# A change to a kernel

A Trainium2 kernel in Tile. Each change is traced through the code before it is run; then its result is given, and at the end why.

## The inputs

From the reference program:

~~~python
D_MODEL = 1024
BATCH = 1
SEQ = 128
DEPTH = 1
DEC_BATCH = 1
DEC_SEQ = 1024
PAST_LEN = 256
GRID_W = 64
EPS = 1e-6
A_HEADS = 4
A_HEAD_DIM = 128
A_WIDTH = A_HEADS * A_HEAD_DIM
CHUNK = 128
MLA_HEADS = 4
QK_NOPE = 128
QK_ROPE = 64
V_HEAD = 128
B_WIDTH = MLA_HEADS * V_HEAD
Q_RANK = 256
KV_RANK = 128
AXIS_PAIRS = QK_ROPE // 4
ROPE_THETA = 10000.0
Q_BLOCK = 128
ATTN_SCALE = 1.0 / math.sqrt(QK_NOPE + QK_ROPE)
IN_WIDTHS = (A_WIDTH, A_WIDTH, A_WIDTH, Q_RANK, KV_RANK, QK_ROPE, B_WIDTH)
IN_WIDTH = 3 * A_WIDTH + Q_RANK + KV_RANK + QK_ROPE + B_WIDTH
MIX_WIDTH = A_WIDTH + B_WIDTH
kernel_name = 'hymba_chunkmlp_mla_diffusion_step'
_drawn_inputs = setup_inputs
def setup_inputs(seed: int = 0) -> dict:
    key = jax.random.key(seed)
    ks = jax.random.split(key, 20)
    def nrm(k, shape, scale=1.0):
        return jax.random.normal(k, shape, jnp.float32) * scale
    return {
        'x_prompt': nrm(ks[0], (BATCH, SEQ, D_MODEL)),
        'x_sample': nrm(ks[1], (DEC_BATCH, DEC_SEQ, D_MODEL)),
        'cache_ckv': nrm(ks[2], (DEC_BATCH, DEPTH, PAST_LEN, KV_RANK)),
        'cache_krope': nrm(ks[3], (DEC_BATCH, DEPTH, PAST_LEN, QK_ROPE)),
        'c': nrm(ks[4], (DEC_BATCH, D_MODEL)),
        'c_ctx': nrm(ks[5], (D_MODEL,)),
        'norm_g': 1.0 + nrm(ks[6], (DEPTH, D_MODEL), 0.02),
        'w_ada': nrm(ks[7], (DEPTH, D_MODEL, 3 * D_MODEL), D_MODEL ** -0.5),
        'b_ada': nrm(ks[8], (DEPTH, 3 * D_MODEL), 0.01),
        'w_in': nrm(ks[9], (DEPTH, D_MODEL, IN_WIDTH), D_MODEL ** -0.5),
        'w_s': nrm(ks[10], (DEPTH, A_HEADS, CHUNK, CHUNK), CHUNK ** -0.5),
        'b_s': nrm(ks[11], (DEPTH, A_HEADS, CHUNK), 0.02),
        'g_v': 1.0 + nrm(ks[12], (DEPTH, A_HEADS, A_HEAD_DIM), 0.02),
        'q_norm_g': 1.0 + nrm(ks[13], (DEPTH, Q_RANK), 0.02),
        'w_uq': nrm(ks[14], (DEPTH, Q_RANK, MLA_HEADS * (QK_NOPE + QK_ROPE)), Q_RANK ** -0.5),
        'kv_norm_g': 1.0 + nrm(ks[15], (DEPTH, KV_RANK), 0.02),
        'w_ukv': nrm(ks[16], (DEPTH, KV_RANK, MLA_HEADS * (QK_NOPE + V_HEAD)), KV_RANK ** -0.5),
        'w_o': nrm(ks[17], (DEPTH, MIX_WIDTH, D_MODEL), MIX_WIDTH ** -0.5),
        'final_g': 1.0 + nrm(ks[18], (D_MODEL,), 0.02),
    }
def setup_inputs(seed=0):
    import zlib
    import numpy as np
    out = dict(_drawn_inputs(seed))
    spreads = {}
    factors = {'cache_ckv': 7.759,
     'cache_krope': 8.0,
     'norm_g': 3.154,
     'b_ada': 5.478,
     'b_s': 65.832,
     'g_v': 73.047,
     'q_norm_g': 23.493,
     'kv_norm_g': 22.283,
     'final_g': 23.186}
    for name, (base, spread) in spreads.items():
        noise = np.random.default_rng([zlib.crc32(name.encode()), seed]).standard_normal(out[name].shape)
        drawn = base * np.exp(spread * noise) if base else spread * noise
        out[name] = __import__('jax').numpy.asarray(drawn.astype(out[name].dtype))
    for name, factor in factors.items():
        out[name] = (out[name] * factor).astype(out[name].dtype)
    return out
~~~

## The kernel

This version passes the check below. Parts that the changes do not touch are left out, as marked.

~~~python
import math
from contextlib import ExitStack
import concourse.bass as bass
import concourse.tile as tile
from concourse import mybir
from concourse.masks import make_identity
from concourse._compat import with_exitstack
F32 = mybir.dt.float32
F32R = mybir.dt.float32r
BF16 = mybir.dt.bfloat16
I32 = mybir.dt.int32
AF = mybir.ActivationFunctionType
ALU = mybir.AluOpType
AX = mybir.AxisListType
PSUM = bass.MemoryType.PSUM
P = 128
NT = 9
NS = 8
# ... lines 19 to 80 left out
def tile_hymba_step(ctx: ExitStack, tc: tile.TileContext, I, O):
    nc = tc.nc
    V, S, G, T = nc.vector, nc.scalar, nc.gpsimd, nc.tensor
    def opened(name, bufs=1, space=None, side=None):
        kw = dict(name=name, bufs=bufs, reuse_waits="tile")
        if space is not None:
            kw["space"] = space
        if side is not None:
            kw["side"] = side
        cm = tc.tile_pool(**kw)
        return cm, cm.__enter__()
    def closed(cm):
        cm.__exit__(None, None, None)
# ... lines 94 to 137 left out
    waiting = []
    def later(dt, fn):
        waiting.append((now[0] + dt, fn))
        waiting.sort(key=lambda w: w[0])
# ... lines 142 to 161 left out
    def need(*keys):
        at_ = now[0]
        while waiting and not made.issuperset(keys):
            due, fn = waiting.pop(0)
            now[0] = due
            fn()
        now[0] = at_
        assert made.issuperset(keys), keys
# ... lines 170 to 173 left out
    def merged(a, b):
        ta, tb = sum(x for x, _ in a) or 1.0, sum(x for x, _ in b) or 1.0
        ia = ib = 0
        da = db = 0.0
        while ia < len(a) or ib < len(b):
            if ib >= len(b) or (ia < len(a) and da / ta <= db / tb):
                da += a[ia][0]
                run(a[ia])
                ia += 1
            else:
                db += b[ib][0]
                run(b[ib])
                ib += 1
    c_pc, pc = opened("pc", side="right")
    c_mx, mx = opened("mx", side="right")
    c_mc, mc = opened("mc", side="right")
    c_sm, sm = opened("sm", bufs=2, side="right")
    c_pt, pst = opened("pst", bufs=2, space=PSUM)
    c_pa, psa = opened("psa", bufs=6, space=PSUM)
# ... lines 193 to 205 left out
    at = pc.tile([P, 8, 2, 2], F32, tag="at", name="at")
    gbias = pc.tile([P, 8], F32, tag="gbias", name="gbias")
    V.scalar_tensor_tensor(gbias, badaT[:, :, 1], 1.0, normg, op0=ALU.add, op1=ALU.mult)
    c_gd, gd = opened("gd", space=bass.MemoryType.DRAM)
# ... lines 210 to 214 left out
    c_ht, ht = opened("ht", side="left")
    c_w1, w1 = opened("w1", side="left")
    c_va, va = opened("va", side="left")
    c_vb, vb = opened("vb", side="left")
# ... lines 219 to 229 left out
    def slot(i, name, shape, dt=F32):
# ... lines 231 to 502 left out
    def rsqrt_steps(key, pool, ssq, n, width, tag, prio, deps, before=None):
# ... lines 504 to 610 left out
    def open_left(*names):
        for n in names:
            opened_as[n], pools[n] = opened(n, side="left")
    def close_left(*names):
        for n in names:
            closed(opened_as.pop(n))
# ... lines 617 to 708 left out
        before = [f"{p}_{n - 1}" for p in ("p5", "p6", "p7", "p3")] if n else ["tp22", "tp22", "tp32", "tp32"]
# ... lines 710 to 843 left out
    def all_channels():
        def spare():
            closed(c_vb)
# ... lines 847 to 850 left out
        def mix_b():
            close_left("vg")
            opened_as["mb"], mb = opened("mb", side="right")
# ... lines 854 to 899 left out
    closed(c_va)
    c_zp, zp = opened("zp", side="right")
# ... lines 902 to 1012 left out
    def q_nope(g, h):
        need(*[("cq", t) for t in range(3 * g, 3 * g + 3)])
# ... lines 1015 to 1021 left out
    def q_rope(t):
        need(("cq", t))
# ... lines 1024 to 1051 left out
    def q_rope_T(t):
        need(("r", t))
# ... lines 1054 to 1078 left out
    def keys(t0, n, kind):
        need(*[("k", t0 + i) for i in range(n)])
# ... lines 1081 to 1088 left out
    def last_keys():
        need(("k", NS))
# ... lines 1091 to 1117 left out
    if True:
# ... lines 1119 to 1121 left out
        for t in range(NT):
# ... lines 1123 to 1139 left out
            merged([(0.62, lambda t=t, k=k: z_chunk(t, k)) for k in range(NK)], beside)
        closed(c_w1)
        c_kv, kv = opened("kv", side="left")
# ... lines 1143 to 1148 left out
        c_ra, ra = opened("ra", side="left")
# ... lines 1150 to 1176 left out
    closed(c_zp)
    closed(c_pa)
    c_at, ap_ = opened("at", side="right")
    c_po, pso = opened("pso", bufs=1, space=PSUM)
    c_ps, pss = opened("pss", bufs=2, space=PSUM)
# ... lines 1182 to 1185 left out
    def softmax(t, h, lat_, con_):
# ... lines 1187 to 1189 left out
        rs = sm.tile([P, 1], F32, tag="rs", name=f"rs{t}{h}", bufs=3)
        e = ap_.tile([P, 1280], F32, tag="e", name=f"e{t}{h}", bufs=6)
        es[t, h] = e
        def start():
            V.tensor_reduce(m[:, 0:1], lat_, axis=AX.X, op=ALU.max)
        def shift():
            V.tensor_reduce(m[:, 1:2], con_, axis=AX.X, op=ALU.max)
            if units or t < 2 or (t, h) == (NS - 1, 3):
                V.tensor_reduce(nb, m, axis=AX.X, op=ALU.max)
                V.tensor_scalar(nb, nb, nscl[:, t : t + 1], None, op0=ALU.mult)
            else:
                V.scalar_tensor_tensor(nb, m[:, 0:1], m[:, 1:2], nscl[:, t : t + 1], op0=ALU.max, op1=ALU.mult)
            apart = t > 0
            later(1.2 if apart else 0.6, lambda: exp(0))
            later(2.3 if apart else 0.6, lambda: exp(1))
            later(3.9 if apart else 3.1 if t == 0 else 2.5, divide)
            later(1.3, lambda: spare_lo(1))
        def exp(i):
            src, sl = ((con_, slice(1024, 1280)), (lat_, slice(0, 1024)))[i]
            S.activation(e[:, sl], src, AF.Exp, bias=nb, scale=scl[:, t : t + 1], accum_out=su[:, i : i + 1])
        def divide():
            V.tensor_tensor(rs, su[:, 0:1], su[:, 1:2], op=ALU.add)
            V.reciprocal(rs, rs)
            G.tensor_scalar(e, e, rs, 0.0, op0=ALU.mult, op1=ALU.add)
            made.add(("e", t, h))
            spare_hi(1 if his and his[0] in heavy else 2)
            spare_lo(2)
            if units and units[0][0] in traw:
                n_ = 1
                paced[0] += 1
                for i in range(n_):
                    unit_of[0](*units.pop(0), 2.2 * i)
        return start, shift
    def logits(ps, qs, sl):
        qh_, ql_, qr_ = qs
        T.matmul(ps, qh_, kch[:, sl], start=True, stop=False)
        T.matmul(ps, qh_, kcl[:, sl], start=False, stop=False)
        T.matmul(ps, ql_, kch[:, sl], start=False, stop=False)
        T.matmul(ps, qr_, krh[:, sl], start=False, stop=False)
        T.matmul(ps, qr_, krl[:, sl], start=False, stop=True)
    def score_steps(t, h):
        g, j = t // 3, t % 3
        sl = slice(j * P, (j + 1) * P)
        a, b = qnh[g][:, h, sl], qnl[g][:, h, sl]
        unrot = qr[g][:, 1, h, sl]
        c_ = s2[:, h % 2, :]
        rot = qr[g][:, 0, h, sl]
        cell = {}
        def lat(half):
            if half == 0:
                cell["s"] = pss.tile([P, 2, 512], F32, tag="s1", name=f"s1{t}{h}", bufs=2)
            logits(cell["s"][:, half, :], (a, b, rot), slice(half * 512, half * 512 + 512))
            if half == 1:
                cell["start"], cell["shift"] = softmax(t, h, cell["s"].rearrange("p a c -> p (a c)"), c_)
                later(1.2, cell["start"])
        def con():
            logits(c_, (a, b, unrot), slice(CTX0, CTX0 + 256))
            later(0.95 if t else 0.7, cell["shift"])
        return [(1.08, lambda: lat(0)), (1.08, lambda: lat(1)), (0.55, con)]
    otile = {}
    def value_steps(t, pr):
        kts = list(range(8)) + [9, 10]
        n = len(kts)
        ns = n // 2
        pts = {}
        hs = (2 * pr, 2 * pr + 1)
        def cols(i):
            return (2 * i, 2 * i + 1)
        def tr(i):
            need(*[("e", t, h) for h in hs])
            ps = pst.tile([P, 512], F32, tag="t", name=f"pT{t}{pr}_{i}")
            w = 0
            for c in cols(i):
                for h in hs:
                    T.transpose(ps[:, w : w + P], es[t, h][:, c * P : (c + 1) * P], ident)
                    w += P
            ph = ap_.tile([P, 512], F32R, tag="ph", name=f"ph{t}{pr}_{i}", bufs=4)
            pl = ap_.tile([P, 512], F32R, tag="pl", name=f"pl{t}{pr}_{i}", bufs=4)
            later(0.5, lambda: S.copy(ph[:, :w], ps[:, :w]))
            def low():
# ... lines 1270 to 1276 stand in the diff
        def av(i):
            need(("p", t, pr, i))
            if i == 0 and pr == 0:
                otile[t] = pso.tile([P, 512], F32, tag="o", name=f"o{t}")
            o = otile[t][:, pr * 256 : pr * 256 + 256]
            ph, pl = pts[i]
            for x, c in enumerate(cols(i)):
                kt, sl = kts[c], slice(x * 256, x * 256 + 256)
                T.matmul(o, vh[:, kt, :], ph[:, sl], start=c == 0, stop=False)
                T.matmul(o, vh[:, kt, :], pl[:, sl], start=False, stop=False)
                T.matmul(o, vl[:, kt, :], ph[:, sl], start=False, stop=c == n - 1)
        cell = {}
        def fin1():
            cell["os"] = ap_.tile([P, 256], F32, tag="os", name=f"os{t}{pr}", bufs=2)
            def out():
                S.copy(cell["os"], otile[t][:, pr * 256 : pr * 256 + 256])
                made.add(("o", t, pr))
            later(0.1, out)
        def fin2():
            need(("o", t, pr))
            ps = pst.tile([P, 512], F32, tag="t", name=f"at{t}{pr}")
            for x, h in enumerate(hs):
                T.matmul(ps[:, x * P : (x + 1) * P], wuv[:, h, :], cell["os"][:, x * P : (x + 1) * P], start=True, stop=True)
            d = mixB[:, hs[0] : hs[1] + 1, t * P : (t + 1) * P]
            later(0.6, lambda: V.tensor_tensor(d, d, ps[:, :256].rearrange("p (h c) -> p h c", h=2), op=ALU.mult))
        return ns, tr, av, fin1, fin2
    woh, wol = {}, {}
    flat = []
    whole = [area[g].rearrange("p a c -> p (a c)") for g in range(3)]
    for cols in whole:
        flat.append([cols[:, n * 1024 : (n + 1) * 1024] for n in range(6)])
    his, los, rank, heavy = [], [], {}, set()
    def split_job(hi, lo, key):
        def low():
            lo()
            made.add(key)
        def high():
            hi()
            later(1.6, lambda: los.append(low))
        rank[high] = 0 if key[0] == "w" else 1
        at_ = sum(1 for fn in his if rank.get(fn, 1) <= rank[high])
        his.insert(at_, high)
    def spare_hi(n):
        for _ in range(min(n, len(his))):
            his.pop(0)()
    def spare_lo(n):
        for _ in range(min(n, len(los))):
            los.pop(0)()
    loads = []
    raw_free = ["wor", "ml"]
    def wo_piece(k, hi, lo):
        woh[k], wol[k] = hi, lo
        loads.append((k, hi, lo))
        next_load()
    def next_load():
        if not loads or (loads[0][0] < 5 and not raw_free):
            return
        k, hi, lo = loads.pop(0)
        if k < 5:
            tag = raw_free.pop(0)
            r = wo.tile([P, 1024], F32, tag=tag, name=f"wor{k}", bufs=2 if tag == "ml" else 1)
        else:
            r = ap_.tile([P, 1280], F32, tag="e", name=f"wor{k}", bufs=6)[:, :1024]
        nc.sync.dma_start(r, I["w_o"][k])
        def low(c_):
            lo_of(lo[:, c_], r[:, c_], hi[:, c_])
            if c_.start and k < 5:
                raw_free.append(tag)
                next_load()
        def ready():
            for i in range(2):
                c_ = slice(i * 512, i * 512 + 512)
                split_job(lambda c_=c_: pool_copy(hi[:, c_], r[:, c_]), lambda c_=c_: low(c_), ("w", k, i))
        later(3.5, ready)
        next_load()
    def wo_need(k):
        while not made.issuperset((("w", k, 0), ("w", k, 1))):
            if los:
                spare_lo(1)
            elif waiting:
# ... lines 1357 to 1360 left out
            else:
                spare_hi(1)
    LEAD = 2
    def own_steps():
# ... lines 1365 to 1389 left out
        def tr():
            need("e8")
# ... lines 1392 to 1401 left out
        def av():
            need("p8")
# ... lines 1404 to 1412 left out
        def up():
            need("o8")
# ... lines 1415 to 1420 left out
    heads = [(t, h) for t in range(NS) for h in range(4)]
    pairs = [(t, p_) for t in range(NS) for p_ in range(2)]
# ... lines 1423 to 1437 left out
    def value_stream(pair, drain=False):
        it = value_steps(*pair)
        steps = []
        for i in range(it[0]):
            steps.append((0.44, lambda i=i: it[1](i)))
            items.append((it, i, i == it[0] - 1))
            advance(steps)
        if drain:
            advance(steps, drain=True)
        return steps
    with tc.manual_schedule(engines=engines):
# ... lines 1449 to 1461 left out
        slots = {}
# ... lines 1463 to 1502 left out
        def need_lo(key):
            while key not in made:
# ... lines 1505 to 1511 left out
                else:
                    spare_hi(1)
# ... lines 1514 to 1533 left out
                store(i, 1, half)
                if i and u + 2 < 8:
                    t_load(u + 2)
                if i and u == 7:
                    open_wo()
            if part == 0:
                sub(G, b11, b12, b11)
                sub(G, b12, b22, b12)
                return
            sub(G, b22, b22, b11)
            sub(G, b21, b21, b22)
            for dt, fn, i in ((3.2, high, 0), (4.6, low, 0), (5.0, high, 1), (6.4, low, 1)):
                later(dt + more, lambda fn=fn, i=i: fn(i))
        def open_wo():
            nonlocal c_wo, wo
            closed(c_tp)
            c_wo, wo = opened("wo", side="left")
            for k in range(2):
                wo_piece(k, *flat[0][2 * k : 2 * k + 2])
        def t_pieces(m, k, hold, wide=512):
            rows = hold.rearrange("p (a c) -> p a c", c=wide)[:, :, wide - 512 :]
            n = rows.shape[1] // 2
            for i in range(n):
                th[m, k + i], tl[m, k + i] = rows[:, 2 * i], rows[:, 2 * i + 1]
            G.dma_start(rows, tdram[m - 1, :, k : k + n].rearrange("p k s c -> p (k s) c"))
        def three(ps, a, b, start, stop):
            (ah, al), (bh, bl) = a, b
            T.matmul(ps, ah, bh, start=start, stop=False)
            T.matmul(ps, ah, bl, start=False, stop=False)
            T.matmul(ps, al, bh, start=False, stop=stop)
        def right(m, k):
            if m == "B11":
                wo_need(k)
                return woh[k][:, 0:512], wol[k][:, 0:512]
            if m == "B21":
                wo_need(k + 4)
                return woh[k + 4][:, 0:512], wol[k + 4][:, 0:512]
            if m == "B22":
                return woh[k + 4][:, 512:1024], wol[k + 4][:, 512:1024]
            return th[int(m[1]), k], tl[int(m[1]), k]
        def product(q, ps, c0=0, c1=512, ks=range(4)):
            if q < 3:
                while ("blk", q) not in made:
                    spare_hi(1) if not los and his else need_lo(("blk", q))
                need(("blk", q))
            blk = ring(q)
            for k in ks:
                bh, bl = right(queue[q][2], k)
                three(ps[:, c0:c1], (blk[:, 0, k, :], blk[:, 1, k, :]), (bh[:, c0:c1], bl[:, c0:c1]), k == 0, k == 3)
        def out_terms(t, ps, c0, c1, ks):
            for k in ks:
                wo_need(k)
                a, b = mh[t][:, k, :], ml[t][:, k, :]
                T.matmul(ps, a, woh[k][:, c0:c1], start=k == 0, stop=False)
                T.matmul(ps, a, wol[k][:, c0:c1], start=False, stop=False)
                T.matmul(ps, b, woh[k][:, c0:c1], start=False, stop=k == NK - 1)
        own = own_steps()
        first = [s_ for i in range(LEAD) for s_ in score_steps(*heads[i])]
        merged(first[:4] + own[:1] + [(0.45, lambda: q_rope_T(7))] + first[4:], [])
        for c in range(len(pairs)):
            sc = [s_ for i in (2 * c + LEAD, 2 * c + LEAD + 1) if i < len(heads) for s_ in score_steps(*heads[i])]
            if c == 0:
                sc = sc[:3] + own[1:2] + sc[3:5] + own[2:3] + sc[5:]
            if not sc:
                break
            if c == 1:
                vs = value_stream(pairs[0])
                merged(sc[:2] + own[3:] + vs[:1] + sc[2:3] + vs[1:2] + sc[3:5], [])
                merged(vs[2:], sc[5:])
            else:
                merged(sc, value_stream(pairs[c - 1]) if c > 0 else [])
            if 2 * c + LEAD + 1 == 5:
                closed(c_ra)
                c_tp, tp = opened("tp", side="left")
                for u in range(2):
                    t_load(u)
                units += [(u, part) for u in range(8) for part in range(2)]
                unit_of.append(t_unit)
            if 2 * c + LEAD + 1 == 27:
                first_jobs()
# ... lines 1614 to 1626 stand in the diff
            xr[t] = ep.tile([P, 1024], F32, tag="xr", name=f"xr{t}", bufs=4)
            (nc.scalar if t in (0, 1) else nc.sync).dma_start(xr[t], I["x"][t])
        def plain(k):
            out_terms(8, wps[8], 512, 1024, [k])
            if k == 3:
                later(0.6, lambda: [t_pieces(3, 2 * n, whole[n][:, 0:4096], 1024) for n in range(2)])
        early = [(0.65, lambda k=k: plain(k)) for k in range(4)]
        early += [(0.65, lambda k=k: product(0, first_banks[0], ks=[k])) for k in range(4)]
        for k in range(3):
            early.append((0.65, lambda k=k: plain(4 + k)))
            early.append((0.65, lambda k=k: product(1, first_banks[1], ks=[k])))
# ... lines 1638 to 1645 stand in the diff
    closed(c_at)
    c_ep, ep = opened("ep", side="right")
    final = ExitStack()
    final.enter_context(tc.manual_schedule(engines=engines))
    spare_hi(len(his))
    while los:
        spare_lo(1)
    def place(name, w, dt=F32R):
        return ep.tile([P, w], dt, tag=name, name=name)
    t4 = [place("t4", 2048)]
    t1h, t1a = place("t1h", 512), place("t1a", 2048)
    gate0, fg = place("gate0", 1024, F32), place("fg", 1024, F32)
    t1c, t1l = place("t1c", 1024), place("t1l", 512)
    t4 += [kv.tile([P, 1024], F32R, tag=n, name=f"{n}t") for n in ("vh", "vl")]
    th[1, 3], tl[1, 3] = t1h, t1l
    gate, ssq = {}, {}
    plan = Plan()
    plan.free.update(T=0.0, V=0.5, S=0.5, G=0.0, D=0.0)
    plan.resources.update(w=1, raw=2)
    step = plan.add
    L, R = slice(0, 512), slice(512, 1024)
    def on_v(key, fn, deps, prio, cost=0.64, **kw):
        step(key, "V", cost, fn, deps, prio, lag=0.12, **kw)
    def on_s(key, fn, deps, prio, cost=0.6, **kw):
        step(key, "S", cost, fn, deps, prio, lag=0.15, **kw)
    def on_g(key, fn, deps, prio, cost=1.42, **kw):
        step(key, "G", cost, fn, deps, prio, lag=0.15, **kw)
    fetched = [None]
    def fetch(key, fn, deps=(), cost=1.35, lag=1.8):
        last_ = [fetched[0]] if fetched[0] else []
        step(key, "D", cost, fn, [*deps, *last_], 0, lag=lag)
        fetched[0] = "|" + key
    def load_gate():
        gate[0] = gate0
        nc.sync.dma_start(gate[0], gdram[0:1, :].broadcast_to([P, 1024]))
    own = {}
    def load_own(i, dma):
        t_ = own[i] = ep.tile([P, 1024], F32, tag="xr", name=f"own{i}", bufs=4)
        dma(t_[:, 0:512], gdram[1:2, 512 * i : 512 * i + 512].broadcast_to([P, 512]))
        dma(t_[:, 512:1024], I["x"][8][:, 512 * i : 512 * i + 512])
    fetch("gate0", load_gate, lag=4.5)
    fetch("T10", lambda: t_pieces(1, 0, t1a), cost=2.7)
    fetch("T12", lambda: t_pieces(1, 2, t1c))
    fetch("T1h", lambda: G.dma_start(t1h, tdram[0, :, 3, 0, :]), cost=0.7)
    fetch("T40", lambda: t_pieces(4, 0, t4[0]), cost=2.7)
    fetch("T1l", lambda: G.dma_start(t1l, tdram[0, :, 3, 1, :]), cost=0.7)
    for k in (2, 3):
        fetch(f"T4{k}", lambda k=k: t_pieces(4, k, t4[k - 1]))
    fetch("own1", lambda: load_own(1, nc.scalar.dma_start))
    for t in (0, 1):
        fetch(f"x{t}", lambda t=t: load_xr(t))
    fetch("fg", lambda: nc.scalar.dma_start(fg, I["final_g"].broadcast_to([P, 1024])))
    smalls = pso.tile([P, 512], F32, tag="o", name="smalls")
    used = [0]
    def small(n):
        c = used[0]
        used[0] += n
        return smalls[:, c : c + n]
    groups = {t: g for g in ((8,), (0, 1), (2, 3), (4, 5), (6,), (7,)) for t in g}
    def square(t, j, junk, c, deps, prio=3.0, src=None):
        g = groups[t]
        def go():
            if g not in ssq:
                ssq[g] = sm.tile([P, 4], F32, tag="fss" if t < 8 else "f8", name=f"fss{t}", bufs=3 if t < 8 else 1)
            i = len(g) * j + g.index(t)
            S.activation(junk(), src() if src else xr[t][:, c], AF.Square, accum_out=ssq[g][:, i : i + 1])
        on_s(f"sq{t}.{j}", go, deps, prio)
    def sums(g, out, prio):
        t, w = g[0], len(g)
        one = small(w)
        on_s(f"n{t}c", lambda: S.copy(one, ssq[g][:, 0:w]), [f"sq{u}.0" for u in g], prio, 0.2)
        on_v(f"n{t}", lambda: V.tensor_tensor(out, one, ssq[g][:, w : 2 * w], op=ALU.add), [f"n{t}c", *(f"sq{u}.1" for u in g)], prio, 0.16)
    def norm(g, prio):
        t, w = g[0], len(g)
        fs, fv, ft, fw = (small(w) for _ in range(4))
        r = lambda: ssq[g][:, 0:w]
        sums(g, fs, prio)
        prev = [f"n{t}"]
        on_s(f"n{t}r", lambda: S.activation(ft, fs, AF.Sqrt, bias=epsb, scale=1.0 / 1024.0), prev, 0.5, 0.3)
        on_v(f"n{t}v", lambda: V.tensor_scalar(fv, fs, -0.5 / 1024.0, -0.5 * EPS, op0=ALU.mult, op1=ALU.add), prev, prio, 0.16)
# ... lines 1726 to 1781 left out
    def pair(n):
# ... lines 1783 to 1792 left out
        def bank(name):
            banks[name] = psw.tile([P, 512], F32, tag="w", name=f"{name}_{n}")
# ... lines 1795 to 1858 left out
    def finish_left():
# ... lines 1860 to 1868 left out
        def left(j):
            cell[j] = psw.tile([P, 512], F32, tag="w", name=f"left{j}")
            if j == 0:
                cell["junk"] = psw.tile([P, 512], F32, tag="w", name="junk")
# ... lines 1873 to 1915 left out
    closed(c_ep)
    closed(c_wo)
    closed(c_kv)
    closed(c_ht)
    closed(c_pw)
    closed(c_po)
    closed(c_pt)
    closed(opened_as["mb"])
    closed(c_sm)
    closed(c_mc)
    closed(c_mx)
    closed(c_pc)
    closed(c_gd)
# ... lines 1929 to 1985 left out
    I = {k: nc.dram_tensor(f"in_{k}", v.shape, mybir.dt.from_np(v.dtype), kind="ExternalInput").ap() for k, v in lay.items()}
# ... lines 1987 to 1997 left out
~~~

## The check

Each version is built for the chip and then run in the instruction-level simulator with its race detector on. The run must end, and the outputs must be finite and agree with the reference within bounds. A version can fail by a data race, a semaphore race, a deadlock, NaN or inf, wrong values, a read of memory that it has not written, or a refusal by the build. The simulator fills memory that was never written with NaN and refuses most reads of bytes that still belong to an earlier tile. Tile gives a tile its slot at its first write; tiles of one tag take their slots in the order in which the code first writes them, while other ready work may be reordered; a deadlock over slots is found when the kernel is built. The race detector takes semaphore waits and drains, with what follows from them, as order. Queue order serves between TensorE's matmuls and transposes, except in the row-tile case below; on another engine it does not order a compute instruction's write after an earlier compute instruction's read, whatever the distance. It also counts as data races, when nothing orders them, two engines on one PSUM bank and 32-partition quadrant, reads included; two matmuls from different row tiles of one tiling mode into one bank and quadrant; and two Pool instructions in which different Q7 cores both read or both write the same 16 partitions, the cores being counted from each operand's start partition. A wait on an engine's compute instruction covers its earlier compute instructions. Most reads of SBUF or PSUM bytes last written under another tensor's name are refused, padding included.

## Change 1, to the kernel above

~~~diff
--- before.py
+++ after.py
@@ -1270,7 +1270,7 @@
                 lo_of(pl[:, :w], ps[:, :w], ph[:, :w])
                 made.add(("p", t, pr, i))
                 if tail:
-                    spare_hi(1)
+                    spare_hi(2)
                     spare_lo(1)
             later(1.15, low)
             pts[i] = (ph, pl)
@@ -1614,13 +1614,15 @@
             if 2 * c + LEAD + 1 == 23:
                 for k in range(3):
                     wo_piece(2 + k, *flat[1][2 * k : 2 * k + 2])
-        need(*[("e", *h) for h in heads[-2:]])
-        closed(c_ps)
-        c_pw, psw = opened("psw", bufs=5, space=PSUM)
         tail.append(1)
         for k, tags in ((5, ("kch", "kcl")), (6, ("krh", "krl"))):
             wo_piece(k, *[kv.tile([P, 1024], F32R, tag=n, name=f"{n}{k}") for n in tags])
         wo_piece(7, *flat[2][0:2])
+        vs = value_stream(pairs[-2])
+        merged(vs[:3], [])
+        need(*[("e", *h) for h in heads[-2:]])
+        closed(c_ps)
+        c_pw, psw = opened("psw", bufs=5, space=PSUM)
         wps[8] = psw.tile([P, 512], F32, tag="w", name="w8")
         first_banks = [psw.tile([P, 512], F32, tag="w", name=f"f{i}") for i in range(3)]
         def load_xr(t):
@@ -1638,8 +1640,6 @@
         early += [(0.65, lambda k=k: product(2, first_banks[2], ks=[k])) for k in range(3)]
         later(0.5, lambda: early_split(2))
         later(2.0, lambda: [t_pieces(2, 2 * n, whole[2][:, 2048 * n + 2048 : 2048 * n + 4096]) for n in range(2)])
-        vs = value_stream(pairs[-2])
-        merged(vs[:3], [])
         merged(vs[3:], early[:10])
         merged(value_stream(pairs[-1], drain=True), early[10:])
         catch_up(1e9)
~~~

### Trace

1. The hunks.
- Hunk 1: in `low` of `value_steps.tr`, `spare_hi(1)` becomes `spare_hi(2)` under `if tail`. It touches the list `his` (among its jobs, Pool copies of `w_o` halves, which read tag `e` and write `kch` and `krh`).
- Hunk 2: `need(("e",7,2),("e",7,3))`, `closed(c_ps)` and the opening of `psw` move below `tail.append(1)`, the three `wo_piece` calls and `merged(vs[:3], [])`. It touches tag `e` (6 slots), PSUM pools `pss`, `psw`, `pst`.
- Hunk 3: `vs = value_stream(pairs[-2])` and `merged(vs[:3], [])` leave their old place after the two `later` calls.

2. The loop's end. There are 32 heads and 16 pairs. Trip c=0 scores heads 2 and 3, and c=7 scores 16 and 17. Trip c=14 scores heads 30 and 31 = (7,2), (7,3), merged with `value_stream(pairs[13])` = (6,1). Trip c=15 breaks. `softmax(7,3)` is called in `lat(1)`, so its `e` tile() call is traced inside the loop. Its first write is `exp(0)`, reached through `con`, `later(0.95, shift)`, `later(1.2, exp(0))`: about 2.15 units after the last score step. `con` is the last entry of `sc`, at 4.87 of 5.42 units (0.90), so at most one short value step follows it. `exp(0)` of (7,3) is therefore still in `waiting` when the loop ends.

3. Write order of tag `e`. `wo_piece(5..7)` calls `next_load`, which for k >= 5 takes `ap_.tile(..., tag="e", bufs=6)` and at once traces `nc.sync.dma_start(r, I["w_o"][k])`. If `loads` still held a k < 5 entry without a free raw tag, these loads would be delayed. Pieces 2 to 4 were queued at trip c=10, four trips earlier, with `spare_hi` called in every `divide`.
- Before: e(7,0), e(7,1), e(7,2), e(7,3), wor5, wor6, wor7, because `need` returned only after both `divide` calls.
- After: wor5, wor6, wor7 are written before e(7,3). For (7,2), `con` is the third of six score steps; its `exp(0)` falls due about 2.15 units after that step starts, at the end of the loop, so it lands just before or just after the loads.

4. Slot count. The tiles are e(6,2), e(6,3), e(7,0), e(7,1), e(7,2), e(7,3) and three `wor`. Five `tr` steps of (6,1) are all traced in trip 14, so e(6,2) and e(6,3) free without later work. Holders when e(7,3) is first written: e(7,0), e(7,1), wor5, wor6, wor7 and e(7,2), which is written earlier than e(7,3) in either case. That is six of six slots, and e(7,3) is the seventh.

5. Which holder can free first? e(7,0) and e(7,1) are read by `tr(0)` to `tr(4)` of pair (7,0), with `ns = 10 // 2 = 5`. `tr(4)` reads columns 1024 to 1280. The last of these steps lies in `vs[3:]`, after `need`. In the old order only wor7 waited for that release, a DMA on the sync queue. Now the waiter is `S.activation(e[:, sl], ...)` on ScalarE. The Trainium skill's PSUM page gives the ScalarE queue as strict FIFO, and the code sits under `tc.manual_schedule`. `tr(i)` needs a `pst` slot (`bufs=2`), and the slot of an earlier `tr` tile is freed by its `S.copy(ph, ps)` and `lo_of`. With at most three `tr` steps in `vs[:3]`, `tr(4)` needs the copy of `tr(2)`, due 0.5 after it. Three steps last near 1.3 to 2 units, while `exp(0)` of (7,3) falls due about 1.6 units after the loop ends. The copy of `tr(2)` falls due at or after that `exp`, so it likely stands behind it on ScalarE. This route forms a cycle.

6. Can a `wor` tile free instead? wor5 needs `pool_copy(hi, r)` for both halves and `lo_of(lo, r, hi)` for both. `ready` is due 3.5 after the load. `his` is drained by `spare_hi`, `low` enters `los` 1.6 later, so no `lo_of` on wor5 is traced before about 5.1. Up to the end of `need`, draining happens in `divide`, `tr.low` or the `spare_lo(1)` that `shift` queues. `divide` of (7,3) is due about 5.5 and begins with Vector work that waits on the blocked `exp`; the Pool scaling of `e` follows. `tr.low` calls fall due by about 3, before `ready`. The second-half `lo_of` therefore stands behind instructions that wait on e(7,3), if it runs on Vector or ScalarE. The body of `lo_of`, `advance`, `run` and `engines` are left out.

7. e(7,2) frees only after pair (7,1), whose `tr` needs e(7,3). No release comes from there.

8. Overwrite of `kch`, `kcl`, `krh`, `krl`. The new tiles are first written by `pool_copy` or `lo_of` after `ready`; all `logits` matmuls were traced by the end of the loop, and the slot wait follows their release. Closed by tag reuse.

9. PSUM. `pst` 2 + `pso` 1 + `psw` 5 = 8 banks, and `psw` still opens after `closed(c_ps)`, which follows `need`, so both `exp` reads of `pss` are traced. `vs[:3]` uses `pst` and `pso` only.

10. `spare_hi(2)` pops up to two jobs, bounded by `len(his)`. It moves copies earlier, while `los` still drains one per call. It does not release wor5 before e(7,3).

11. Weighing. Step 4 gives seven live `e` tiles for six slots. Steps 5 to 7 show each release queued behind the blocked `exp` on the printed timings. The margin in step 5 is thin and rests on omitted step costs, so a pass remains possible. No race or unwritten read appeared. The forecast is a slot deadlock found at build.

Verdict before the run: it deadlocks (chance of passing: 36 in 100).

### Result

The version deadlocked.

~~~text
DeadlockException: Deadlock detected!
Tile e73_5736 (needed by I-5809, InstActivation from kernel.py::1209) is waiting for a slot of tag 'e' of pool 'at' (bufs=6); all of that tag's slots are held by e70_5520, e71_5590, e72_5669, wor5_5772, wor6_5776, wor7_5778.
If the tiles on a line above must be live at the same time, raise bufs= for their tag or give some of them another tag.
  line 1988, in kernel: with tile.TileContext(nc) as tc, tc.manual_schedule(engines=_ORDERED):
~~~

## Trying a fix

Steps 3 to 5 found this fault. `e73_5736` is the waiter at I-5809, and `e70`, `e71`, `e72`, `wor5`, `wor6`, `wor7` hold all six slots of tag `e`. One load has to follow the last `exp`; `wor7` is the one that already waited for e(7,0) before the change.

~~~diff
--- before.py
+++ after.py
@@ -1618,8 +1618,8 @@
         for k, tags in ((5, ("kch", "kcl")), (6, ("krh", "krl"))):
             wo_piece(k, *[kv.tile([P, 1024], F32R, tag=n, name=f"{n}{k}") for n in tags])
-        wo_piece(7, *flat[2][0:2])
         vs = value_stream(pairs[-2])
         merged(vs[:3], [])
         need(*[("e", *h) for h in heads[-2:]])
+        wo_piece(7, *flat[2][0:2])
         closed(c_ps)
         c_pw, psw = opened("psw", bufs=5, space=PSUM)
~~~

At the first write of e(7,3) the other holders are e(7,0), e(7,1), e(7,2), `wor5` and `wor6`, so six slots suffice. `wor7` becomes the seventh tile and waits on the sync queue, as it did before the change. Its Pool copies still must not hold up the transposes that free its slot; `ready` now falls later, which helps, while `spare_hi(2)` pulls copies forward. Left-out scheduling code and the shifted order of the last jobs remain the main risks. Chance of passing: 70 in 100.

The patched version passed the check.

The run confirms that keeping `wo_piece(7, ...)` below `need` cures the deadlock; the patched version was not run on a chip. It gives up only the early queuing of piece 7. Pieces 5 and 6, the early `merged(vs[:3], [])` and `spare_hi(2)` stay, and no run tested each alone. No second printed place needs mending. That the later `ready` helps rests on left-out lines.

## Why change 1 failed

Tile gives a slot at the first write, so what counts is the order of first writes and not the place of the tile() calls. Before the change, `need(*[("e", *h) for h in heads[-2:]])` forced the deferred `exp` writes of (7,3) ahead of all three loads, and that order protected these lines. The seventh tile was then a DMA on the sync queue, on which `tr(4)` does not depend; the patched version restores this for `wor7` alone.

On a chip. The build stops while the instructions are being ordered, so no program exists and nothing reaches a chip.

The trace in hindsight. Step 4 decided it: its six holders and the seventh tile, e(7,3), match the message exactly. Step 6 has one false number, "`divide` of (7,3) is due about 5.5". The delays are 0.95 + 3.9 = 4.85 after `con`, about 4.3 on the clock by which step 5 dates `exp(0)` at 1.6. The finding of step 6 survives, since 4.3 also precedes the earliest `lo_of` on wor5 at 5.1. Step 3 also wrongly puts `exp(0)` of (7,2) "at the end of the loop": it falls due 2.15 units after that `con` starts, and the score steps from that start on last 3.26 units, so on the printed costs it falls due before the loop ends. Step 4's count holds either way. The result settles step 3's doubt about delayed loads and step 11's doubt that a release comes in time. The timings in steps 3, 5 and 6 rested on the left-out `run`, `advance`, `lo_of` and `engines`; the cycle through `S.copy` is an inference that needs the left-out order of the value steps, and the message does not name it. The patched version's pass agrees with the count: with one load fewer ahead of e(7,3), the six slots suffice.

To carry over. When a load into a shared tag moves above a `need` that forces deferred first writes of that tag, list the tiles in order of first write and count them against `bufs`. Then check which instruction takes the first tile over the count, and whether the releases it waits for are queued behind it on an ordered engine.
